# A change to a kernel

A Trainium2 kernel in Tile. Each change is traced through the code before it is run; then its result is given, and at the end why.

## The inputs

From the reference program:

~~~python
D_MODEL = 2048
BATCH = 1
SEQ = 256
DEPTH = 2
GRID_W = 64
N_MIXERS = 2
HEAD_DIM = 128
A_HEADS = 16
A_KV_HEADS = 4
ROPE_THETA = 10000.0
A_Q_BLOCK = 128
A_QKV_WIDTH = (A_HEADS + 2 * A_KV_HEADS) * HEAD_DIM
B_GROUPS = ((128, 1), (512, 4), (2048, 16))
B_HEADS_PER_GROUP = 8
B_Q_BLOCK = 64
B_WIDTH = len(B_GROUPS) * B_HEADS_PER_GROUP * HEAD_DIM
B_QKV_WIDTH = 3 * B_WIDTH
REL_BUCKETS = 32
REL_MAX_DISTANCE = 1024
D_FF = 5632
CONV_WIDTH = 3
EPS = 1e-6
NEG_INF = -1e30
N_A_LAYERS = (DEPTH + 1) // 2
N_B_LAYERS = DEPTH // 2
kernel_name = "hybrid_axial_gqa_dilated_convffn_encoder"
_drawn_inputs = setup_inputs
def setup_inputs(seed: int = 0) -> dict:
    key = jax.random.key(seed)
    ks = jax.random.split(key, 16)
    f32 = jnp.float32
    nrm = lambda k, shape, sc: jax.random.normal(k, shape, f32) * sc
    return {
        "x": jax.random.normal(ks[0], (BATCH, SEQ, D_MODEL), f32),
        "a_w_qkv": nrm(ks[1], (N_A_LAYERS, D_MODEL, A_QKV_WIDTH), D_MODEL ** -0.5),
        "a_w_o": nrm(ks[2], (N_A_LAYERS, A_HEADS * HEAD_DIM, D_MODEL), (A_HEADS * HEAD_DIM) ** -0.5),
        "a_q_gain": 1.0 + nrm(ks[3], (N_A_LAYERS, HEAD_DIM), 0.02),
        "a_k_gain": 1.0 + nrm(ks[4], (N_A_LAYERS, HEAD_DIM), 0.02),
        "b_w_qkv": nrm(ks[5], (N_B_LAYERS, D_MODEL, B_QKV_WIDTH), D_MODEL ** -0.5),
        "b_w_o": nrm(ks[6], (N_B_LAYERS, B_WIDTH, D_MODEL), B_WIDTH ** -0.5),
        "rel_bias": nrm(ks[7], (REL_BUCKETS, len(B_GROUPS) * B_HEADS_PER_GROUP), 0.5),
        "mix_norm": 1.0 + nrm(ks[8], (DEPTH, D_MODEL), 0.02),
        "ffn_norm": 1.0 + nrm(ks[9], (DEPTH, D_MODEL), 0.02),
        "w_up": nrm(ks[10], (DEPTH, D_MODEL, 2 * D_FF), D_MODEL ** -0.5),
        "conv_w": nrm(ks[11], (DEPTH, CONV_WIDTH, 2 * D_FF), CONV_WIDTH ** -0.5),
        "conv_b": nrm(ks[12], (DEPTH, 2 * D_FF), 0.01),
        "w_down": nrm(ks[13], (DEPTH, D_FF, D_MODEL), D_FF ** -0.5),
        "final_norm": 1.0 + nrm(ks[14], (D_MODEL,), 0.02),
    }
def setup_inputs(seed=0):
    import zlib
    import numpy as np
    out = dict(_drawn_inputs(seed))
    spreads = {}
    factors = {'a_q_gain': 8.0,
     'a_k_gain': 8.0,
     'mix_norm': 8.0,
     'conv_b': 5.507,
     'final_norm': 21.625,
     'ffn_norm': 4.929,
     'rel_bias': 3.565}
    for name, (base, spread) in spreads.items():
        noise = np.random.default_rng([zlib.crc32(name.encode()), seed]).standard_normal(out[name].shape)
        drawn = base * np.exp(spread * noise) if base else spread * noise
        out[name] = __import__('jax').numpy.asarray(drawn.astype(out[name].dtype))
    for name, factor in factors.items():
        out[name] = (out[name] * factor).astype(out[name].dtype)
    return out
~~~

## The kernel

This version passes the check below. Parts that the changes do not touch are left out, as marked.

~~~python
from contextlib import ExitStack
import concourse.bass as bass
import concourse.tile as tile
from concourse import mybir
from concourse._compat import with_exitstack
F32 = mybir.dt.float32
F32R = mybir.dt.float32r
AF = mybir.ActivationFunctionType
ALU = mybir.AluOpType
AX = mybir.AxisListType
P = 128
D = 2048
NT = 256
NKT = D // P
EPS = 1e-6
NPAIR = 11
NROW = 32 * NPAIR
HALVES = ((0, 6), (6, 11))
SCALE = 128.0 ** -0.5
NRAW, NHL = 4, 4
AHEAD = 60
NWARM = 11
QC = [(q, c) for q in range(4) for c in range(4)]
BY_POOL, BY_ACT, BY_DVE = QC[:7], QC[7:13], QC[13:]
@with_exitstack
def tile_encoder(ctx: ExitStack, tc: tile.TileContext, x, xT, w_a, w_ao, q_gain, k_gain, w_b, w_bo,
                 rel_bias, gains, w_up, conv, w_down, final_norm, rope, ident_c, onehot, out):
    nc = tc.nc
    PS = bass.MemoryType.PSUM
    cpool = ctx.enter_context(tc.tile_pool(name="cpool", bufs=1))
    hpool = ctx.enter_context(tc.tile_pool(name="hpool", bufs=1))
    spool = ctx.enter_context(tc.tile_pool(name="spool", bufs=1))
    small = ctx.enter_context(tc.tile_pool(name="small", bufs=2))
    accp = ctx.enter_context(tc.tile_pool(name="accp", bufs=4, space=PS))
    psp = ctx.enter_context(tc.tile_pool(name="psp", bufs=4, space=PS))
    dpool = ctx.enter_context(tc.tile_pool(name="dpool", bufs=1, space=bass.MemoryType.DRAM))
    ident = cpool.tile([P, P], F32, name="ident")
    gain = cpool.tile([P, 4, NKT], F32, name="gain")
    nhalf = cpool.tile([P, 8], F32, name="nhalf")
    act0 = cpool.tile([P, 8], F32, name="act0")
# ... lines 41 to 44 left out
    h = hpool.tile([P, 2, D], F32, name="h")
    small.tile([P, 8], F32, name="space", bufs=1)
    uid = [0]
    def nm(s):
        uid[0] += 1
        return f"{s}_{uid[0]}"
    def ps_tile():
        return psp.tile([P, 512], F32, tag="ps", name=nm("ps"))
    turn = [0]
    def copy(o, i):
        turn[0] ^= 1
        if turn[0]:
            nc.scalar.activation(o, i, AF.Copy)
        else:
            nc.vector.tensor_copy(o, i)
    pending, spare, beside = [], [], []
    def start(gen):
        if next(gen, StopIteration) is not StopIteration:
            pending.append(gen)
    def step(mid=False):
        if mid:
            beside[:] = [g for g in beside if next(g, StopIteration) is not StopIteration]
            return
        while pending:
            if next(pending[0], StopIteration) is not StopIteration:
                return
            pending.pop(0)
        if spare and next(spare[0], StopIteration) is StopIteration:
            spare.pop(0)
    def drain(keep=0):
        while len(pending) > keep or beside:
            step(True)
            if len(pending) > keep:
                step()
    extra, count = [None], [0]
    def raw_tile():
        count[0] += 1
        if extra[0] and count[0] % 3 == 0:
            pool, tags = extra[0]
            tags.append(tags.pop(0))
            return pool.tile([P, 2, 512], F32, tag=tags[0], name=nm("raw"), bufs=2 if len(tags) == 1 else 1)
        return spool.tile([P, 2, 512], F32, tag="raw", name=nm("raw"), bufs=NRAW)
    def of_m(x, m):
        return x[m] if isinstance(x, tuple) else x[:, m * P:(m + 1) * P]
    def feed(accs, lhs, kg, wap, first, last, by_m=False, pieces=1, mid=None, begun=()):
        raws, w = [], 2048 // pieces
        for i in range(max(pieces, 2)):
            if pieces < 4 or i % 2 == 0:
                raws.append(raw_tile())
            w = min(w, 1024)
            r = raws[-1].rearrange("p a c -> p (a c)")
            k = i % 2 if pieces == 4 else 0
            nc.sync.dma_start(r[:, k * w:(k + 1) * w], wap[:, i * w:(i + 1) * w])
            if mid is not None:
                mid(i)
        def mms(order):
            for m, kt in order:
                (wh, wl), j = hls[kt // 2], kt % 2
                xh, xl = lhs[4 * kg + kt][:2]
                st, sp = first and kt == 0 and m not in begun, last and kt == 3
                xh, xl = of_m(xh, m), of_m(xl, m)
                nc.tensor.matmul(accs[m], xh, wh[:, j, :], start=st, stop=False)
                nc.tensor.matmul(accs[m], xh, wl[:, j, :], start=False, stop=False)
                nc.tensor.matmul(accs[m], xl, wh[:, j, :], start=False, stop=sp)
        hls = []
        for s in range(2):
            wh = spool.tile([P, 2, 512], F32R, tag="wh", name=nm("wh"), bufs=NHL)
            wl = spool.tile([P, 2, 512], F32R, tag="wl", name=nm("wl"), bufs=NHL)
            r = raws[s]
            with tc.high_priority(offset=AHEAD):
                for i in range(max(pieces // 2, 1)):
                    c = slice(i, i + 1) if pieces == 4 else slice(0, 2)
                    nc.scalar.activation(wh[:, c], r[:, c], AF.Copy)
                    nc.vector.tensor_tensor(wl[:, c], r[:, c], wh[:, c].bitcast(F32), ALU.subtract)
            hls.append((wh, wl))
            if not by_m:
                for kt in (2 * s, 2 * s + 1):
                    mms([(m, kt) for m in range(2)])
                    step(kt % 2 == 0)
        if by_m:
            mms([(m, kt) for m in range(2) for kt in range(4)])
    def new_acc():
        return [accp.tile([P, 512], F32, tag="acc", name=nm("acc")) for _ in range(2)]
    def project(w, n, lhs, kgs, by_m=False):
        accs = new_acc()
        for i, kg in enumerate(kgs):
            end = i == len(kgs) - 1
            feed(accs, lhs, kg, w[n, kg], i == 0, end, by_m and end)
        return accs
    def fast_unit(acc, pick, wap0, wap1, begun, end, spot):
        def load(wap, i):
            r = raw_tile()
            nc.sync.dma_start(r.rearrange("p a c -> p (a c)"), wap[:, i * 1024:(i + 1) * 1024])
            return r
        b11, b21, b22, b12 = load(wap0, 0), load(wap0, 1), load(wap1, 1), load(wap1, 0)
        t1, t2, t4 = (spot(i) for i in range(3))
        sums = {3: (t1, b11, b12), 5: (b12, b12, b22), 7: (t2, t1, b22), 6: (t4, t2, b21)}
        for i, (q, r) in enumerate(((1, b11), (2, b21), (3, b22), (5, t1), (7, b12), (6, t2), (4, t4))):
            wh = spool.tile([P, 2, 512], F32R, tag="wh", name=nm("wh"), bufs=NHL)
            wl = spool.tile([P, 2, 512], F32R, tag="wl", name=nm("wl"), bufs=NHL)
            with tc.high_priority(offset=AHEAD):
                if q in sums:
                    nc.vector.tensor_tensor(*sums[q], ALU.add)
                nc.scalar.activation(wh, r, AF.Copy)
                nc.vector.tensor_tensor(wl, r, wh.bitcast(F32), ALU.subtract)
            xh, xl = pick[q]
            for j in range(2):
                st = q not in begun and j == 0
                sp = q in end and j == 1
                nc.tensor.matmul(acc[q], xh[:, j], wh[:, j], start=st, stop=False)
                nc.tensor.matmul(acc[q], xh[:, j], wl[:, j], start=False, stop=False)
                nc.tensor.matmul(acc[q], xl[:, j], wh[:, j], start=False, stop=sp)
            begun.add(q)
            step(i % 2 == 0)
    def fold(acc, n0, n1, one, two):
        def hs(m, n):
            return h[:, m, n * 512:(n + 1) * 512]
        tt = nc.vector.tensor_tensor
        a, v, w, c = one[:, 0], one[:, 1], two[:, 0], two[:, 1]
        nc.scalar.activation(a, acc[1], AF.Copy)
        yield
        tt(v, acc[6], a, ALU.subtract)
        tt(w, acc[7], v, ALU.add)
        yield
        tt(c, acc[5], v, ALU.add)
        tt(v, acc[5], w, ALU.add)
        yield
        tt(hs(0, n0), hs(0, n0), a, ALU.add)
        tt(hs(1, n0), hs(1, n0), w, ALU.subtract)
        yield
        tt(hs(0, n1), hs(0, n1), c, ALU.add)
        tt(hs(1, n1), hs(1, n1), v, ALU.add)
    def pair(wd, ns, lhs, order, spot, folds, post, hurry=0, ready=None):
        (a2, a4), (a3, a8) = new_acc(), new_acc()
        acc, begun = {2: a2, 3: a3, 4: a4, 8: a8}, set()
        sides = [a2, a4], [a3, a8]
        fasts = [kg for kg, side in order if side is None]
        added = []
        def finish(side):
            add_residual(sides[side], ns[side])
            added.append(side)
        def closing():
            yield from fold(acc, *ns, *folds())
            for side in range(2 if post else 0):
                yield
                while side not in added:
                    yield
                post(ns[side])
        for i, (kg, side) in enumerate(order):
# ... lines 194 to 221 left out
    def project_last(w, n, lhs, kgs, first_done, last_done):
        accs = new_acc()
        for i, kg in enumerate(kgs[:-2]):
            feed(accs, lhs, kg, w[n, kg], i == 0, False)
        tail = []
        for kg in kgs[-2:]:
            hls = []
            for i in range(2):
                raw = raw_tile()
                wh, wl = (spool.tile([P, 2, 512], F32R, tag=t, name=nm(t), bufs=NHL) for t in ("wh", "wl"))
# ... lines 232 to 236 left out
            tail.append((kg, hls))
        def mms(o, m, cols, kg, hls, first, last):
            for kt in range(4):
                (wh, wl), j = hls[kt // 2], kt % 2
                xh, xl = lhs[4 * kg + kt][:2]
                xh, xl = of_m(xh, m), of_m(xl, m)
                nc.tensor.matmul(o, xh, wh[:, j, cols], start=first and kt == 0, stop=False)
                nc.tensor.matmul(o, xh, wl[:, j, cols], start=False, stop=False)
                nc.tensor.matmul(o, xl, wh[:, j, cols], start=False, stop=last and kt == 3)
        for i, (kg, hls) in enumerate(tail):
# ... lines 247 to 254 left out
        last_done(accs[1], parts)
    def project2(w, n0, n1, lhs, kgs, late, first_done, hook=None, cuts=(), drained=()):
        a0, a1 = new_acc(), new_acc()
        cuts = (0, *cuts, len(kgs) - late, len(kgs))
        for c0, c1 in zip(cuts, cuts[1:]):
            part, end = range(c0, c1), c1 == len(kgs)
            if end:
                drain()
                for gen in drained:
                    start(gen())
            for accs, n in ((a0, n0), (a1, n1)):
                for i in part:
                    kg = kgs[i]
                    mid = hook and hook(n == n0, kg)
                    feed(accs, lhs, kg, w[n, kg], i == 0, i == len(kgs) - 1,
                         pieces=4 if hook and i < 2 else 2 if hook else 1, mid=mid)
                if end and n == n0:
                    first_done(a0)
        return a1
    def split_in_order(hi, lo, src):
        tc.keep_in_program_order(nc.scalar.activation(hi, src, AF.Copy))
        tc.keep_in_program_order(nc.vector.tensor_tensor(lo, src, hi.bitcast(F32), ALU.subtract))
    def split(hi, lo, src):
        if lo is None:
            copy(hi, src)
            return
        nc.scalar.activation(hi, src, AF.Copy)
        nc.vector.tensor_tensor(lo, src, hi.bitcast(F32), ALU.subtract)
    def split_scaled(hi, lo, src, sc):
        nc.scalar.activation(hi, src, AF.Copy, scale=sc)
        if lo is None:
            return
        nc.vector.scalar_tensor_tensor(lo, src, sc, hi.bitcast(F32), ALU.mult, ALU.subtract)
    def mm3(o, lhsT, rhs, ls, rs, start, stop):
        (lh, ll), (rh, rl) = lhsT, rhs
        if ll is None:
            nc.tensor.matmul(o, lh[ls], rh[rs], start=start, stop=stop)
            return
        nc.tensor.matmul(o, lh[ls], rh[rs], start=start, stop=False)
        nc.tensor.matmul(o, lh[ls], rl[rs], start=False, stop=False)
        nc.tensor.matmul(o, ll[ls], rh[rs], start=False, stop=stop)
    def pair_tile(pool, shape, tag, bufs=1, whole=False):
        if whole:
            return pool.tile(shape, F32, tag=tag + "h", name=nm(tag), bufs=bufs), None
        return tuple(pool.tile(shape, F32R, tag=tag + c, name=nm(tag + c), bufs=bufs) for c in "hl")
    def new_hT(kt):
        t = hpool.tile([P, 2 * NT], F32R, tag=f"x{kt}", name=nm("xh"))
        return t[:, :NT], t[:, NT:], t
    def pair_slot(kt, shape, dt=F32, name="pr"):
        return hpool.tile(shape, dt, tag=f"a{kt // 2}", name=nm(name))
    def new_slots(kts):
        slots = {}
        for kt in kts[::2]:
            t = slots["t", kt] = pair_slot(kt, [P, 4, NT], F32R, "a")
            for j in range(2):
                slots[kt + j] = t[:, 2 * j], t[:, 2 * j + 1]
        return slots
    def sumsq_cols(ss, n, junk):
        for m in range(2):
            nc.scalar.activation(junk(), h[:, m, n * 512:(n + 1) * 512], AF.Square,
                                 accum_out=ss[:, m, n:n + 1])
    def quad_tile(pool, tag, bufs=1):
        return pool.tile([P, 4, 8, 32], F32, tag=tag, name=nm("quad"), bufs=bufs)
    def wide_tile(pool, tag, bufs=1):
        return pool.tile([P, 8, P], F32, tag=tag, name=nm("wide"), bufs=bufs)
    def quad_T(quad, at, src):
        nc.vector.transpose(quad[:, :, at, :], src.rearrange("p (x c t) -> p c x t", c=4, t=32))
    def quad_move(o, quad, qcs=QC):
        for q, c in qcs:
            nc.gpsimd.tensor_copy(o[32 * c:32 * c + 32, :, 32 * q:32 * q + 32],
                                  quad[32 * q:32 * q + 32, c])
    def block_T(o, s, b, g):
        rows, cols = slice(32 * g, 32 * g + 32), slice(32 * b, 32 * b + 32)
        nc.vector.transpose(o[cols].rearrange("p a (m t) -> p a m t", m=2)[:, :, :, rows],
                            s[rows].rearrange("p m (a c) -> p a m c", c=P)[:, :, :, cols])
    next_space = [None]
    def quad_place(o, quad, i0, i1):
        for i in range(i0, i1):
            q, c = QC[i]
            dst, src = o[32 * c:32 * c + 32, :, 32 * q:32 * q + 32], quad[32 * q:32 * q + 32, c]
            if i % 2:
                nc.scalar.activation(dst, src, AF.Copy)
            else:
                nc.gpsimd.tensor_copy(dst, src)
    def late_transpose(hT, n, g, pool, tag, new_quad):
        def put(kt, src):
            hT[kt] = new_hT(kt)
            split_scaled(*hT[kt][:2], src, gain[:, g, kt:kt + 1])
# ... lines 343 to 375 left out
    def rsqrt_mean(dst, ss, n, eps=EPS):
        w = ss.shape[-1]
        ms = small.tile([P, w], F32, tag="ms", name=nm("ms"))
        nc.vector.tensor_scalar(ms, ss, 1.0 / n, eps, op0=ALU.mult, op1=ALU.add)
        nc.gpsimd.tensor_tensor(dst, ms, nhalf[:, :w], ALU.pow)
    warm = spool.tile([P, 2, 512], F32R, tag="wl", name="warm", bufs=NHL)
    nc.vector.memset(warm[:, 0, :].bitcast(F32), 0.0)
    wps = ps_tile()
    for _ in range(NWARM):
        nc.tensor.matmul(wps, warm[:, 0, :P], warm[:, 0, :], start=True, stop=True)
    def finish_rstd(ss):
        tot = small.tile([P, 2], F32, tag="tot", name=nm("tot"))
        nc.vector.tensor_reduce(tot, ss, axis=AX.X, op=ALU.add)
        rstd = small.tile([P, 2], F32, tag="rstd", name=nm("rstd"))
        rsqrt_mean(rstd, tot, D)
        return rstd
    def add_residual(accs, n):
        for m in range(2):
            hs = h[:, m, n * 512:(n + 1) * 512]
            nc.vector.tensor_tensor(hs, accs[m], hs, ALU.add)
    def new_ss():
        return small.tile([P, 2, 4], F32, tag="ss", name=nm("ss"))
    def junk_of(pool):
        return lambda: pool.tile([P, 512], F32, tag="junk", name=nm("junk"))
    def load_taps(l):
        cr = spool.tile([P, 3, P], F32, tag="cr", name=nm("cr"), bufs=1)
        cw = spool.tile([P, NROW], F32, tag="cw", name=nm("cw"), bufs=1)
# ... lines 403 to 405 left out
        def turn():
            yield
            t = ps_tile()
            for a in range(3):
                w = min(P, NROW - a * P)
                nc.tensor.transpose(t[:, a * P:a * P + w], cr[:w, a, :], ident[:w, :w])
            nc.vector.tensor_copy(cw, t[:, :NROW])
        return cw, turn()
    def evac_scaled(pool, accs, rstd, bufs=2):
        o = pool.tile([P, 2, 512], F32, tag="stg", name=nm("stg"), bufs=bufs)
        for m in range(2):
            nc.scalar.activation(o[:, m, :], accs[m], AF.Copy, scale=rstd[:, m:m + 1])
        return o
    def ffn(l, hT, ss_in, cw, g_next, last, side=None):
        with tc.tile_pool(name=nm("fpool"), bufs=1) as fp:
# ... lines 421 to 423 left out
            wide_tile(fp, "cv")
            fp.tile([P, 6, 2, P], F32R, tag="sx", name=nm("sx"), bufs=2)
# ... lines 426 to 428 left out
            part = small.tile([P, 2], F32, tag="part", name=nm("part"), bufs=1)
            hTn, ss = {}, new_ss()
            fins = []
            def fin(c0, c1):
                return fins[c0 // 512][:, c0 % 512:(c1 - 1) % 512 + 1]
            def load_fin():
                for n in range(4):
                    fins.append(hpool.tile([P, 512], F32, tag=f"x{n}", name=nm("fin")))
                    nc.gpsimd.dma_start(fins[n], final_norm[n * 512:(n + 1) * 512].partition_broadcast(P))
            def tap(n, j, i):
                k = 16 * n + 4 * (0, 2, 1, 3)[i] + j
                return cw[:, k:k + 1]
            def u_tile(i):
                return fp.tile([P, 4 * 2 * 129], F32, tag=f"u{i}", name=nm("u"))
            us = []
            def spot(i):
                return u_tile(i)[:, :1024].rearrange("p (a c) -> p a c", a=2)
            def folds():
                return [fp.tile([P, 2, 512], F32, tag=t, name=nm("fold")) for t in ("stg", "st")]
            def new_us():
                us[:] = [u_tile(i).rearrange("p (j m t) -> p j m t", j=4, m=2) for i in range(3)]
                for u in us:
                    nc.gpsimd.memset(u[:, :, 0, P:], 0.0)
            def halves(v):
                return v.rearrange("p (m t) -> p m t", m=2)
            def conv(blk):
# ... lines 455 to 461 left out
                for j in range(4):
# ... lines 463 to 466 left out
                    if j == 1:
                        yield
            def turned(s, u, by_act=False):
                quad = quad_tile(fp, "quad", 2)
                for m in range(2):
                    quad_T(quad, slice(m, 8, 2), s[:, m])
                for i, (q, c) in enumerate(QC):
                    o = u[32 * c:32 * c + 32, :, :, 32 * q:32 * q + 32]
                    src = quad[32 * q:32 * q + 32, c].rearrange("p (j m) t -> p j m t", m=2)
                    if i % 2 == 0 or not by_act:
                        nc.gpsimd.tensor_copy(o, src)
                    else:
                        nc.scalar.activation(o, src, AF.Copy)
            def gate_gen(accs, blk, value):
                s = evac_scaled(fp, accs, rstd, 1)
                yield
                if value is None:
                    turned(s, blk[1])
                    return
                yield from product(value)
                with tc.issue_after(value[4].pop()):
                    turned(s, blk[1])
            def product(value, eng=nc.gpsimd):
                n, u, cv, cg, made, _, _ = value
                yield from conv((n, u, cv))
                made.append(eng.tensor_tensor(cv, cg, cv, ALU.mult).ins)
            def value_gen(accs, blk, gate, last):
                s = evac_scaled(fp, accs, rstd, 1)
                yield
                turned(s, blk[1], blk[0] - NPAIR in (HALVES[0][1] - 1, NPAIR - 1))
                for _ in range(1 if last else 4):
                    yield
                yield from conv(gate)
                nc.scalar.activation(gate[2], gate[2], AF.Silu)
                if last is not None:
                    yield
                    yield from act_split(last)
            def act_split(value):
                slots, k0 = value[5:]
                cv = value[2]
                if k0 // 4 in fast:
                    slots[-1 - k0 // 4], *parts = combined(cv, k0)
                    if hf == 1:
                        plain_too(k0, 20 + 2 * fast.index(k0 // 4), *parts)
                    ready.add(k0 // 4)
                    yield
                    return
                for j in range(4):
                    hi, lo = slots[k0 + j]
                    tc.keep_in_program_order(nc.scalar.activation(hi, cv[:, j, :], AF.Copy))
                    nc.vector.tensor_tensor(lo, cv[:, j, :], hi.bitcast(F32), ALU.subtract)
                    if j == 1:
                        yield
                ready.add(k0 // 4)
            def combined(cv, k0):
                v = cv.rearrange("p (b j) (m t) -> p b j m t", b=2, m=2)
                st = fp.tile([P, 4, 2, P], F32, tag="st", name=nm("st"))
                a11, a21, a12, a22 = v[:, 0, :, 0], v[:, 0, :, 1], v[:, 1, :, 0], v[:, 1, :, 1]
                for o, x, y in ((0, a21, a22), (2, a21, a11), (1, a11, st[:, 0]), (3, a12, st[:, 1])):
                    nc.vector.tensor_tensor(st[:, o], x, y, ALU.subtract)
                own = [pair_slot(k0 + 2 * i, [P, 4, 2, P], F32R, "s") for i in range(2)]
                sx = fp.tile([P, 6, 2, P], F32R, tag="sx", name=nm("sx"), bufs=2)
                hA, lA, hB, lB = sx[:, 0:2], sx[:, 2:4], sx[:, 4], sx[:, 5]
                split_in_order(*own, st)
                split_in_order(hA, lA, v[:, :, :, 0])
                split_in_order(hB, lB, a22)
# ... lines 533 to 535 left out
                return pick, v, sx
            def plain_too(k0, spot, v, sx):
                c = pair_slot(spot, [P, 2, 2, P], F32R, "c")
                split_in_order(c[:, 0], c[:, 1], v[:, 0, :, 1])
                for kt in range(4):
                    b, j = divmod(kt, 2)
                    one = (sx[:, 4, j], sx[:, 5, j]) if b else (c[:, 0, j], c[:, 1, j])
                    slots[k0 + kt] = (sx[:, b, j], one[0]), (sx[:, 2 + b, j], one[1])
            def flush(value):
                yield
                yield from product(value, nc.vector)
                ready.add("u")
                yield
                yield
                yield from act_split(value)
            def next_u():
                us.append(us.pop(0))
                return us[0]
            kgs = list(range(4))
            ready = set()
            for hf, (p0, p1) in enumerate(HALVES):
                slots = {}
                ready.clear()
                new_us()
                fast = (1, 2)
                last_value = None
                for p in range(p0, p1):
                    k0 = 4 * (p - p0)
                    slots.update(new_slots(range(k0, k0 + 4)))
                    cg = fp.tile([P, 4, NT], F32, tag="cg", name=nm("cg"))
                    cv = fp.tile([P, 4, NT], F32, tag="cv", name=nm("cv"))
                    gate, value = (p, next_u(), cg), (NPAIR + p, next_u(), cv, cg, [], slots, k0)
                    def gate_done(accs, gate=gate, last_value=last_value):
                        start(gate_gen(accs, gate, last_value))
                    if p == 0:
                        va = project2(w_up[l], 0, NPAIR, hT, kgs, 1, gate_done)
                    else:
                        gate_done(project(w_up[l], p, hT, kgs))
                        va = project(w_up[l], NPAIR + p, hT, kgs)
                    start(value_gen(va, value, gate, last_value))
                    last_value = value
                    if p == 1 and side is not None:
                        spare.append(side())
                start(flush(last_value))
                def post(n):
                    if hf == 1 and last:
                        for m in range(2):
                            hs = h[:, m, n * 512:(n + 1) * 512]
                            nc.scalar.activation(junk(), hs, AF.Square, accum_out=ss[:, m, n:n + 1])
                            nc.gpsimd.tensor_tensor(hs, hs, fin(n * 512, (n + 1) * 512), ALU.mult)
                        if n == 2:
                            nc.vector.tensor_reduce(part, ss[:, :, :3], axis=AX.X, op=ALU.add)
                            nc.vector.tensor_scalar(part, part, 1.0 / D, EPS, op0=ALU.mult, op1=ALU.add)
                    elif hf == 1:
                        sumsq_cols(ss, n, junk)
                        start(late_transpose(hTn, n, g_next, fp, "cg", lambda: quad_tile(fp, "quad", 2)))
                def done(accs, n):
                    add_residual(accs, n)
                    post(n)
                def square_into(hs, sc):
                    nc.vector.scalar_tensor_tensor(junk()[:, :hs.shape[-1]], hs, 1.0, hs, ALU.mult, ALU.mult,
                                                   accum_out=sc)
                def root(sc, base):
                    ms = small.tile([P, 1], F32, tag="ms", name=nm("ms"))
                    nc.vector.tensor_scalar(ms, sc, 1.0 / D, base, op0=ALU.mult, op1=ALU.add)
                    r = small.tile([P, 1], F32, tag="rstd", name=nm("rstd"))
                    nc.gpsimd.tensor_tensor(r, ms, nhalf[:, :1], ALU.pow)
                    return r
                outv = out.rearrange("(p m) c -> m p c", m=2)
                def put(m, c0, c1, how, r):
                    hs = h[:, m, c0:c1]
                    if how == "fin":
                        nc.vector.scalar_tensor_tensor(hs, hs, r, fin(c0, c1), ALU.mult, ALU.mult)
                    elif how == "act":
                        nc.scalar.activation(hs, hs, AF.Copy, scale=r)
                    else:
                        nc.vector.tensor_scalar(hs, hs, r, None, op0=ALU.mult)
                def send(m, c0, c1, eng):
                    eng.dma_start(outv[m, :, c0:c1], h[:, m, c0:c1])
                def first_out(acc):
                    hs = h[:, 0, 1536:]
                    nc.vector.tensor_tensor(hs, acc, hs, ALU.add)
                    square_into(hs, ss[:, 0, 3:4])
                    r = root(ss[:, 0, 3:4], part[:, 0:1])
                    put(0, 1536, 2048, "fin", r)
                    put(0, 0, 1024, "act", r)
                    put(0, 1024, 1536, "act", r)
                    send(0, 0, 1024, nc.sync)
                    send(0, 1024, 2048, nc.sync)
                def last_out(acc, parts):
                    hs = h[:, 1, 1536:]
                    nc.vector.tensor_tensor(hs, acc, hs, ALU.add)
                    s2 = small.tile([P, 2], F32, tag="s2", name=nm("s2"), bufs=1)
# ... lines 629 to 631 left out
                    base = small.tile([P, 1], F32, tag="base", name=nm("base"), bufs=1)
                    nc.vector.tensor_scalar(base, s2[:, 0:1], 1.0 / D, part[:, 1:2], op0=ALU.mult, op1=ALU.add)
                    nc.gpsimd.tensor_tensor(ha, ha, fin(1536, 1536 + NT), ALU.mult)
                    nc.vector.tensor_tensor(hb, parts[1], hb, ALU.add)
                    square_into(hb, s2[:, 1:2])
                    r = root(s2[:, 1:2], base)
# ... lines 638 to 641 left out
                    put(1, 1024, 1536 + NT, "dve", r)
                    send(1, 1024, 1536, nc.sync)
                    put(1, 1536 + NT, 2048, "fin", r)
                    send(1, 1536, 2048, nc.sync)
                np_ = p1 - p0
                wd = w_down[l][:, p0:p1]
                extra[0] = fp, ["raw2"]
                if last and hf == 1:
                    load_fin()
                rest = [kg for kg in range(np_) if kg not in fast]
                both = {kg: [(kg, 0), (kg, 1)] for kg in rest}
                f0, f1 = ([(kg, None)] for kg in fast)
                if hf == 0:
                    for ns in (0, 1), (2, 3):
                        pair(wd, ns, slots, both[0] + both[3] + [(4, 0)] + f0 + [(4, 1), (5, 0)] + f1 + [(5, 1)], spot, folds,
                             None, 3 * (ns[0] == 0), ready)
                    continue
                accs = new_acc()
                for kg in range(np_):
                    while kg not in ready:
                        step()
                    feed(accs, slots, kg, wd[0, kg], kg == 0, kg == np_ - 1)
                    for _ in range(3):
                        if pending:
# ... lines 666 to 680 left out
        return hTn, ss
    def out_proj(w, slots, kgs, late, g_next, junk, pool, tag, new_quad, cuts=(), units=None):
        hTn, ss = {}, new_ss()
        def post(n):
            sumsq_cols(ss, n, junk)
            start(late_transpose(hTn, n, g_next, pool, tag, new_quad))
        def done(accs, n):
            add_residual(accs, n)
            post(n)
# ... lines 690 to 704 left out
        return hTn, ss
    def recombined(kg, slots, own, tmp):
        (hi0, lo0), (hi1, lo1) = ([slots["t", kt][:, o::2, :] for o in range(2)] for kt in (4 * kg, 4 * kg + 2))
        r, st = tmp(), tmp()
        for b, (hi, lo) in enumerate(((hi0, lo0), (hi1, lo1))):
# ... lines 710 to 713 left out
        a11, a21, a12, a22 = v[:, 0, :, 0], v[:, 0, :, 1], v[:, 1, :, 0], v[:, 1, :, 1]
# ... lines 715 to 719 left out
        hi, lo = own(kg)
        split_in_order(hi, lo, st)
        hi, lo = (t.rearrange("p i (j t) -> p i j t", j=2) for t in (hi, lo))
        pick = {1: (hi0[:, :, :P], lo0[:, :, :P]), 2: (hi1[:, :, :P], lo1[:, :, :P]), 4: (hi1[:, :, P:], lo1[:, :, P:])}
# ... lines 724 to 726 left out
    def evac_split(pool, accs, rstd, whole=None):
        hi, lo = pair_tile(pool, [P, 2, 512], "v") if whole is None else (whole, None)
        for m in range(2):
            split_scaled(hi[:, m, :], lo if lo is None else lo[:, m, :], accs[m], rstd[:, m:m + 1])
        return hi, lo
# ... lines 732 to 744 left out
    def heads_T_dve(o, s, pool, tag):
        hi, lo = o
        t = hi if lo is None else pool.tile([P, 4, NT], F32, tag=tag, name=nm("tT"))
        for b in range(4):
            if b:
                yield
            for g in range(4):
                block_T(t, s, b, g)
        if lo is not None:
            split(hi, lo, t)
    def mixer_a():
        with tc.tile_pool(name="apool", bufs=1) as ap:
# ... lines 757 to 759 left out
            rp = ap.tile([P, 2, 2, P], F32, tag="pTh", name="rp", bufs=4)
            gbs = ap.tile([P, 4, P], F32, tag="pTl", name="gbs", bufs=4)
            tabs = {}
            rstd = []
            def tables():
                nc.sync.dma_start(rp, rope)
                for i, (nme, g) in enumerate((("k", k_gain), ("q", q_gain))):
                    gb = gbs[:, i, :]
                    nc.sync.dma_start(gb, g.partition_broadcast(P))
                    ct = ap.tile([P, 2, P], F32, name="ct_" + nme)
                    st = ap.tile([P, 2, P], F32, name="st_" + nme)
# ... lines 771 to 778 left out
            def load_xT(n):
                xt = ap.tile([P, 4, NT], F32, tag=("qTh", "qTl", "vh", "vl")[n], name=nm("xt"))
                def load(j0, j1):
                    nc.sync.dma_start(xt[:, j0:j1, :], xT[:, 4 * n + j0:4 * n + j1, :])
                def prep(j):
                    kt = 4 * n + j
                    hT[kt] = new_hT(kt)
                    split_scaled(*hT[kt][:2], xt[:, j, :], gain[:, 0, kt:kt + 1])
# ... lines 787 to 792 left out
                def mid(i):
                    if i < 3:
                        load(i + 1, i + 2)
                    prep(i)
                return mid
            def load_x(n):
                nc.sync.dma_start(h[:, :, n * 512:(n + 1) * 512],
                                  x[:, n * 512:(n + 1) * 512].rearrange("(p m) c -> p m c", m=2))
                sumsq_cols(ss_in, n, junk)
# ... lines 802 to 815 left out
            def qk_post(accs, which, keep, scale=1.0, spread=False):
                s = evac_scaled(ap, accs, rstd[0], 1)
                ct, st = tabs[which]
                ssq = small.tile([P, 8], F32, tag="ssq", name=nm("ssq"))
                r = small.tile([P, 8], F32, tag="rqk", name=nm("rqk"), bufs=3)
                ro = ap.tile([P, 2, 512], F32, tag="ro", name=nm("ro"))
                t2 = ap.tile([P, 2, 512], F32, tag="t2", name=nm("t2"))
# ... lines 823 to 848 left out
            def k_gen(accs):
                keep = []
                yield from qk_post(accs, "k", keep)
                ro, rk = keep
                yield
                for m in range(2):
                    kv = ro[:, m, :].rearrange("p (a c) -> p a c", a=4)
                    nc.vector.tensor_tensor(kv, kv, rk[:, 4 * m:4 * m + 4, None].to_broadcast([P, 4, P]),
                                            ALU.mult)
                yield
                yield from heads_T_dve(kT, ro, ap, "t2")
# ... lines 860 to 863 left out
            def attend(g, accs):
                keep = []
                yield from qk_post(accs, "q", keep, SCALE, g > 0)
                ro, rq = keep
                rqv = rq.rearrange("p (m a) -> p m a", m=2)
                qT = pair_tile(ap, [P, 4, NT], "qT")
                yield
                beside.append(weigh(g, ro, rq, rqv, qT))
            def weigh(g, ro, rq, rqv, qT):
# ... lines 873 to 875 left out
                for i in range(4):
# ... lines 877 to 881 left out
                    mx = small.tile([P, 2], F32, tag="mx", name=nm("mx"), bufs=3)
# ... lines 883 to 888 left out
                    l = small.tile([P, 2], F32, tag="l", name=nm("l"), bufs=3)
# ... lines 890 to 919 left out
            def new_pT():
                return pair_tile(ap, [P, 4, P], "pT", 4)
            def turn_pair(i, prs):
                quad = pair_slot(16 + i, [P, 4, 8, 32], name="quad")
                for j in range(2):
                    yield
                    quad_T(quad, slice(4 * j, 4 * j + 4), prs[j].rearrange("p m c -> p (m c)"))
                return quad
            def by_transfer(g, i, prs):
                quad = yield from turn_pair(i, prs)
                there = dpool.tile([P, 4, 256], F32, tag="there", name=nm("there"), bufs=3)
# ... lines 931 to 942 left out
                def pTs():
                    for j in range(2):
                        pT = new_pT()
                        split_in_order(*(t.rearrange("p x (q t) -> p q x t", q=4) for t in pT),
                                       o[:, :, 4 * j:4 * j + 4, :])
                        yield pT
                yield from times_v(g, i, pTs())
            def by_copies(g, i, prs):
                quad = yield from turn_pair(i, prs)
                o = pair_slot(20 + i, [P, 8, P], name="wide")
                quad_move(o, quad)
                for _ in range(3):
                    yield
                def pTs():
                    for j in range(2):
                        pT = new_pT()
                        split_in_order(*pT, o[:, 4 * j:4 * j + 4])
                        yield pT
                yield from times_v(g, i, pTs())
            def by_identity(g, i, prs):
                def pTs():
                    for j in range(2):
                        t = ps_tile().rearrange("p (x c) -> p x c", c=P)
                        for m in range(2):
                            for kt in range(2):
                                nc.tensor.transpose(t[:, 2 * m + kt, :], prs[j][:, m, kt * P:(kt + 1) * P], ident)
                        pT = new_pT()
                        split(*pT, t)
                        yield pT
                yield
                yield
                yield from times_v(g, i, pTs())
            for g in range(4):
                start(attend(g, project(w_a, g, hT, kgs)))
            return *out_proj(w_ao, slots, kgs, 1, 1, junk, ap, "t2",
                             lambda: pair_slot(16, [P, 4, 8, 32], name="quad"), (2,)), cw
    scr = dpool.tile([24, 1024], F32, name="scr")
    def bias_lines():
        oc, oh, ln = (pair_slot(kt, [P, 1024], dt, t) for kt, t, dt in ((18, "oc", F32), (20, "oh", F32R), (22, "ln", F32)))
        nc.gpsimd.dma_start(oc, onehot)
        rb = small.tile([P, 24], F32, name="rb", bufs=1)
        nc.gpsimd.memset(rb, 0.0)
        nc.gpsimd.memset(rb[32:33, :], -1e30)
        nc.gpsimd.dma_start(rb[:32, :], rel_bias)
        nc.gpsimd.tensor_copy(oh, oc)
        rh, rl = (small.tile([P, 24], F32R, name=t, bufs=1) for t in ("rh", "rl"))
        nc.gpsimd.tensor_copy(rh, rb)
        nc.gpsimd.tensor_tensor(rl, rb, rh.bitcast(F32), ALU.subtract)
        for c in range(2):
            for _ in range(2):
                yield
            t = ps_tile()
            for part in (rh, rl):
                nc.tensor.matmul(t[:24, :], part, oh[:, c * 512:(c + 1) * 512], start=part is rh, stop=part is rl)
            nc.vector.tensor_copy(ln[:24, (1 - c) * 512:(2 - c) * 512][:, ::-1], t[:24, :])
        yield
        nc.gpsimd.dma_start(scr, ln[:24, :])
    def mixer_b(hT, ss_in):
        with tc.tile_pool(name="bpool", bufs=1) as bp:
# ... lines 1002 to 1008 left out
            btg = bp.tile([P, 2, 4, P], F32, tag="btg", name="btg")
            def lines(first, start, n=4):
                return bass.AP(tensor=scr.tensor, offset=scr.offset + first * 1024 + start - (P - 1),
                               ap=[[1, P], [1024, n], [1, P]])
            def biases(hf, g):
                if g == 0:
                    bt0 = [bp.tile([P, 2, 2, NT], F32, tag=f"e{n}", name=nm("bt0")) for n in range(2)]
# ... lines 1016 to 1028 left out
            for hf in range(2):
                nmx = small.tile([P, 3, 8], F32, tag="nmx", name=nm("nmx"))
                lsum = small.tile([P, 3, 8], F32, tag="lsum", name=nm("lsum"))
                nmv = nmx.rearrange("p g (m a) -> p g m a", m=2)
                probs = []
                e = small.tile([P, 3, 8], F32, tag="e", name=nm("e"))
                def k_gen(accs, kT):
                    ks = evac_scaled(bp, accs, rstd)
                    yield
                    yield
                    yield from heads_T_dve(kT, ks, bp, "vl")
                def s_gen(g, accs, kT, bts, nmx=nmx, lsum=lsum, nmv=nmv, probs=probs, e=e):
# ... lines 1041 to 1045 left out
                    W = NT if g == 0 else P
                    for i in range(4):
# ... lines 1048 to 1053 left out
                        lg = bp.tile([P, 2, NT], F32, tag="lg", name=nm("lg"), bufs=2)
# ... lines 1055 to 1075 left out
                    mn = small.tile([P, 8], F32, tag="mn", name=nm("mn"))
# ... lines 1077 to 1086 left out
                def value_stage(hf=hf, probs=probs, e=e, vs=vs):
                    turned, pTs, outs = {}, {}, {}
                    def turn_heads(quad, n, heads, first):
                        for i in heads:
                            if n < 2:
# ... lines 1092 to 1102 left out
                    def place(quad, n):
                        o = wide_tile(bp, ("kTh", "kTl", "qTh", "qTl")[n])
                        if hf == 1 and n > 1:
                            quad_place(o, quad, 0, 16)
                        else:
                            quad_move(o, quad)
                        if n < 2:
                            for i in range(2):
                                turned[0, 2 * n + i] = o[:, 4 * i:4 * i + 4].rearrange("p x c -> p (x c)")
                        else:
                            for i in range(4):
                                turned[n - 1, i] = o[:, 2 * i:2 * i + 2].rearrange("p x c -> p (x c)")
                    def new_quad():
                        return quad_tile(bp, "stg", 2)
                    def round_head(i):
                        both = bp.tile([P, 2, 2 * NT], F32R, tag="pT", name=nm("pT"), bufs=2)
                        pTs[i] = hi, lo = both[:, 0], both[:, 1]
                        src = turned.pop((0, i))
                        tc.keep_in_program_order(nc.scalar.activation(hi, src, AF.Copy))
                        nc.vector.tensor_tensor(lo, src, hi.bitcast(F32), ALU.subtract)
# ... lines 1123 to 1177 left out
                v12 = [bp.tile([P, 2, 512], F32, tag=f"e{n}", name=nm("v12")) for n in range(2)]
                for g in range(3):
                    accs = project(w_b, 6 * g + 4 + hf, hT, kgs)
                    vs[g] = evac_split(bp, accs, rstd, v12[g - 1] if g else None)
                    if g == 0:
                        start(value_stage())
            def own(kg):
                return pair_tile(bp, [P, 4, NT], "qT" if kg else "kT")
            def tmp():
                return bp.tile([P, 4, NT], F32, tag="pT", name=nm("tmp"), bufs=2)
            def spot(i):
                t = ("vh", 1) if i == 0 else ("pT", 2)
                return bp.tile([P, 2, 512], F32, tag=t[0], name=nm("sum"), bufs=t[1])
            def folds():
                return [bp.tile([P, 2, 512], F32, tag=t, name=nm("fold")) for t in ("btg", "vh")]
            return *out_proj(w_bo, slots, [0, 2, 4, 1, 3, 5], 3, 3, junk, bp, "vl", lambda: quad_tile(bp, "stg", 2),
                             (), ((0, 2), own, tmp, spot, folds, (bp, ["e0", "e1"]))), cw
    hT, ss, cw = mixer_a()
    hT, ss = ffn(0, hT, ss, cw, 2, False, bias_lines)
    hT, ss, cw = mixer_b(hT, ss)
    ffn(1, hT, ss, cw, None, True)
def _bucket(rel):
    import numpy as np
    nb, exact = 16, 8
    n = np.abs(rel)
    nf = np.maximum(n, 1).astype(np.float32)
    big = exact + (np.log(nf / np.float32(exact)) / np.float32(np.log(1024 / exact))
                   * np.float32(nb - exact)).astype(np.int32)
    big = np.minimum(big, nb - 1)
    return np.where(rel > 0, nb, 0) + np.where(n < exact, n, big)
# ... lines 1208 to 1218 left out
    oh = np.zeros((P, 1024), np.float32)
# ... lines 1220 to 1227 left out
    return rope, np.eye(P, dtype=np.float32), oh
def _pack(w):
    k, n = w.shape
    return w.reshape(k // 512, 4, P, n // 512, 512).transpose(3, 0, 2, 1, 4).reshape(n // 512, k // 512, P, 2048)
def kernel(**inputs):
# ... lines 1233 to 1237 left out
    rope, eye, oh = _constants()
# ... lines 1239 to 1263 left out
    for name, v in ins:
        v = np.ascontiguousarray(v)
        arrays[f"in_{name}_dram"] = v
        args.append(nc.dram_tensor(f"in_{name}_dram", v.shape, mybir.dt.from_np(v.dtype), kind="ExternalInput").ap())
    args.append(nc.dram_tensor("out_0_dram", (NT, D), F32, kind="ExternalOutput").ap())
# ... lines 1269 to 1273 left out
~~~

## The check

Each version is built for the chip and then run in the instruction-level simulator with its race detector on. The run must end, and the outputs must be finite and agree with the reference within bounds. A version can fail by a data race, a semaphore race, a deadlock, NaN or inf, wrong values, a read of memory that it has not written, or a refusal by the build. The simulator fills memory that was never written with NaN and refuses most reads of bytes that still belong to an earlier tile. Tile gives a tile its slot at its first write; tiles of one tag take their slots in the order in which the code first writes them, while other ready work may be reordered; a deadlock over slots is found when the kernel is built.

## Change 1, to the kernel above

~~~diff
--- before.py
+++ after.py
@@ -1,4 +1,5 @@
 from contextlib import ExitStack
+from functools import partial
 import concourse.bass as bass
 import concourse.tile as tile
 from concourse import mybir
@@ -19,6 +20,8 @@
 SCALE = 128.0 ** -0.5
 NRAW, NHL = 4, 4
 AHEAD = 60
+UP = 1, 4, 6, 7, 10
+UP_ORDER = (1, 0), (2, 0), (3, 0), (1, 1), (0, None), (2, 1), (3, 1)
 NWARM = 11
 QC = [(q, c) for q in range(4) for c in range(4)]
 BY_POOL, BY_ACT, BY_DVE = QC[:7], QC[7:13], QC[13:]
@@ -137,7 +140,7 @@
             nc.sync.dma_start(r.rearrange("p a c -> p (a c)"), wap[:, i * 1024:(i + 1) * 1024])
             return r
         b11, b21, b22, b12 = load(wap0, 0), load(wap0, 1), load(wap1, 1), load(wap1, 0)
-        t1, t2, t4 = (spot(i) for i in range(3))
+        t1, t2, t4 = (b11, b22, b21) if spot is None else (spot(i) for i in range(3))
         sums = {3: (t1, b11, b12), 5: (b12, b12, b22), 7: (t2, t1, b22), 6: (t4, t2, b21)}
         for i, (q, r) in enumerate(((1, b11), (2, b21), (3, b22), (5, t1), (7, b12), (6, t2), (4, t4))):
             wh = spool.tile([P, 2, 512], F32R, tag="wh", name=nm("wh"), bufs=NHL)
@@ -151,9 +154,10 @@
             for j in range(2):
                 st = q not in begun and j == 0
                 sp = q in end and j == 1
-                nc.tensor.matmul(acc[q], xh[:, j], wh[:, j], start=st, stop=False)
-                nc.tensor.matmul(acc[q], xh[:, j], wl[:, j], start=False, stop=False)
-                nc.tensor.matmul(acc[q], xl[:, j], wh[:, j], start=False, stop=sp)
+                a, b = (x[j] if isinstance(x, tuple) else x[:, j] for x in (xh, xl))
+                nc.tensor.matmul(acc[q], a, wh[:, j], start=st, stop=False)
+                nc.tensor.matmul(acc[q], a, wl[:, j], start=False, stop=False)
+                nc.tensor.matmul(acc[q], b, wh[:, j], start=False, stop=sp)
             begun.add(q)
             step(i % 2 == 0)
     def fold(acc, n0, n1, one, two):
@@ -511,6 +515,7 @@
                     ready.add(k0 // 4)
                     yield
                     return
+                slots.update(new_slots(range(k0, k0 + 4)))
                 for j in range(4):
                     hi, lo = slots[k0 + j]
                     tc.keep_in_program_order(nc.scalar.activation(hi, cv[:, j, :], AF.Copy))
@@ -551,8 +556,63 @@
             def next_u():
                 us.append(us.pop(0))
                 return us[0]
+            picks = {}
+            def sums(kg, at, r, st):
+                hts = [hT[4 * kg + j][:2] for j in range(4)]
+                for j, (hi, lo) in enumerate(hts):
+                    nc.vector.tensor_tensor(r[:, j], hi.bitcast(F32), lo.bitcast(F32), ALU.add)
+                    if j == 1:
+                        yield
+                v = r.rearrange("p (b j) (m t) -> p b j m t", b=2, m=2)
+                st = st.rearrange("p i (j t) -> p i j t", j=2)
+                a11, a21, a12, a22 = v[:, 0, :, 0], v[:, 0, :, 1], v[:, 1, :, 0], v[:, 1, :, 1]
+                yield
+                for o, x, y in ((0, a21, a22), (2, a21, a11), (1, a11, st[:, 0]), (3, a12, st[:, 1])):
+                    nc.vector.tensor_tensor(st[:, o], x, y, ALU.subtract)
+                yield
+                own = [pair_slot(at + 2 * i, [P, 4, 2, P], F32R, "s") for i in range(2)]
+                split_in_order(*own, st)
+                pick = {q: tuple(tuple(hts[b + j][i][:, m * P:(m + 1) * P] for j in range(2)) for i in range(2))
+                        for q, b, m in ((1, 0, 0), (2, 2, 0), (4, 2, 1))}
+                for q, i in ((5, 0), (6, 1), (7, 2), (3, 3)):
+                    pick[q] = own[0][:, i], own[1][:, i]
+                picks[kg] = pick
+            def up_pair(p, order, gate_done):
+                (a2, a4), (a3, a8) = new_acc(), new_acc()
+                acc, begun = {2: a2, 3: a3, 4: a4, 8: a8}, set()
+                sides, ns = ((a2, a4), (a3, a8)), (p, NPAIR + p)
+                tt = nc.vector.tensor_tensor
+                for i, (kg, side) in enumerate(order):
+                    later = {s for _, s in order[i + 1:]}
+                    if side is None:
+                        acc.update({q: ps_tile() for q in (1, 5, 6, 7)})
+                        end = [q for q, s in ((1, None), (5, None), (6, None), (7, None), (2, 0), (4, 0), (3, 1))
+                               if not later & {None, s}]
+                        fast_unit(acc, picks[kg], *(w_up[l][n, kg] for n in ns), begun, end, None)
+                    else:
+                        mine = ((2, 4), (3, 8))[side]
+                        feed(sides[side], hT, kg, w_up[l][ns[side], kg], not begun.issuperset(mine),
+                             not later & {side, None}, begun=[m for m in range(2) if mine[m] in begun])
+                        begun.update(mine)
+                    if 0 in begun or not begun >= {1, 2} or later & {0, None}:
+                        continue
+                    begun.add(0)
+                    a, t = junk(), fp.tile([P, 2, 512], F32, tag="st", name=nm("fold"))
+                    v, w = t[:, 0], t[:, 1]
+                    nc.scalar.activation(a, acc[1], AF.Copy)
+                    tt(v, acc[6], a, ALU.subtract)
+                    tt(w, acc[7], v, ALU.add)
+                    tt(a2, a2, a, ALU.add)
+                    tt(a4, a4, w, ALU.subtract)
+                    gate_done((a2, a4))
+                    tt(v, acc[5], v, ALU.add)
+                    tt(w, acc[5], w, ALU.add)
+                tt(a3, a3, v, ALU.add)
+                tt(a8, a8, w, ALU.add)
+                return a3, a8
             kgs = list(range(4))
             ready = set()
+            extra[0] = fp, ["raw2"]
             for hf, (p0, p1) in enumerate(HALVES):
                 slots = {}
                 ready.clear()
@@ -561,14 +621,18 @@
                 last_value = None
                 for p in range(p0, p1):
                     k0 = 4 * (p - p0)
-                    slots.update(new_slots(range(k0, k0 + 4)))
                     cg = fp.tile([P, 4, NT], F32, tag="cg", name=nm("cg"))
                     cv = fp.tile([P, 4, NT], F32, tag="cv", name=nm("cv"))
                     gate, value = (p, next_u(), cg), (NPAIR + p, next_u(), cv, cg, [], slots, k0)
                     def gate_done(accs, gate=gate, last_value=last_value):
                         start(gate_gen(accs, gate, last_value))
+                    first = partial(sums, 0, (20, 16)[hf], cg, cv)
+                    if p == p0 and hf == 1:
+                        start(first())
                     if p == 0:
-                        va = project2(w_up[l], 0, NPAIR, hT, kgs, 1, gate_done)
+                        va = project2(w_up[l], 0, NPAIR, hT, kgs, 1, gate_done, None, (), [first])
+                    elif p in UP:
+                        va = up_pair(p, UP_ORDER, gate_done)
                     else:
                         gate_done(project(w_up[l], p, hT, kgs))
                         va = project(w_up[l], NPAIR + p, hT, kgs)
@@ -645,7 +709,6 @@
                     send(1, 1536, 2048, nc.sync)
                 np_ = p1 - p0
                 wd = w_down[l][:, p0:p1]
-                extra[0] = fp, ["raw2"]
                 if last and hf == 1:
                     load_fin()
                 rest = [kg for kg in range(np_) if kg not in fast]
@@ -978,7 +1041,7 @@
                              lambda: pair_slot(16, [P, 4, 8, 32], name="quad"), (2,)), cw
     scr = dpool.tile([24, 1024], F32, name="scr")
     def bias_lines():
-        oc, oh, ln = (pair_slot(kt, [P, 1024], dt, t) for kt, t, dt in ((18, "oc", F32), (20, "oh", F32R), (22, "ln", F32)))
+        oc, oh, ln = (pair_slot(kt, [P, 1024], dt, t) for kt, t, dt in ((14, "oc", F32), (16, "oh", F32R), (18, "ln", F32)))
         nc.gpsimd.dma_start(oc, onehot)
         rb = small.tile([P, 24], F32, name="rb", bufs=1)
         nc.gpsimd.memset(rb, 0.0)
~~~

### Trace

1. Hunks in order.
 - `partial`, `UP`, `UP_ORDER`: constants only.
 - `fast_unit`: with `spot is None`, the sums go in place into raw tiles `b11, b22, b21`.
 - `fast_unit` matmuls: `a, b` chosen from a tuple or an AP.
 - `act_split`: `new_slots` moved here, hpool tags `a{k0//2}` and the next one.
 - `picks`, `sums`, `up_pair`: use `cg`, `cv`, `junk`, `st`, hpool tags a10/a11 or a8/a9, four `acc` and four `ps` banks.
 - `extra[0]` moved to the start of `ffn`, tag `raw2`.
 - Call sites for `first`, `project2(..., [first])`, `up_pair`.
 - `bias_lines`: slots 18,20,22 become 14,16,18, that is a7,a8,a9.

2. In-place sums. Does any raw lose a value too early? The order is q=1 (b11), 2 (b21), 3 (b22), 5, 7, 6, 4. At q=3, b11 becomes b11+b12, and b11 was split at q=1. At q=5, b12 becomes b12+b22. At q=7, b22 becomes t1+b22, after its split at q=3 and its read at q=5. At q=6, b21 becomes t2+b21, after its split at q=2. Every overwrite follows the last read in program order, and Tile tracks write-after-read, so `high_priority` cannot cross it.

3. Algebra. `st` holds s0=a21-a22, s2=a21-a11, s1=a11-s0, s3=a12-s1. `pick` maps 5→s0, 6→s1, 7→s2, 3→s3, 1→a11, 2→a12, 4→a22.
 - C11 = M1+M2: `tt(a2, a2, a)`.
 - C21 = M4-(M7+M6-M1): the b11 coefficient is a22-s1+a11 = a21, b12 and b22 cancel, b21 gives a22.
 - C12 = M3+M5+M6-M1: b12 gives s0+s1 = a11, b22 gives s3+s1 = a12, b11 gives 0.
 - C22 = M5+M7+M6-M1: b12 gives a21, b22 gives a22.
 
 `w` is subtracted from `a4` before `tt(w, acc[5], w, ...)` changes it. The gate receives (a2,a4), rows 0 and 1 of column n0; the value receives (a3,a8). The values agree.

4. Accumulation flags over `UP_ORDER`. (1,0): begun is empty, so a2 and a4 start. (2,0), (3,0): superset, no start. (3,0) has later={1,None}, so no stop. (1,1): a3 and a8 start. (0,None): q=2,3,4 are in begun and do not start; q=1,5,6,7 start. With later={1}, `end` contains 1,5,6,7,2,4 and not 3. (3,1) stops a3 and a8. The fold condition holds at i=4 only, because `begun.add(0)` blocks the later trips. Each group has its own bank, so the PSUM page's warning about two groups' first flags in one bank does not arise.

5. Operand legality. `tt(a2, a2, a)`, `tt(v, acc[6], a)` and `tt(a3, a3, v)` have one PSUM input and one SBUF input, given that `junk()` is SBUF; its binding is in a left-out line, though `junk_of(pool)` and `square_into` fit that. The Trainium skill's PSUM page allows VectorE at most one PSUM tensor input and 4-byte writes; these are F32. Tuple elements are `hT` slices [128,128] in F32R, and `own[0][:, i][:, j]` is also [128,128] in F32R. Legal.

6. Is `picks[0]` set before it is read? Hf 0: `drained` starts `sums` after `drain()`, with all of `hT` made. It needs three advances; the feed of kg 3 for a0 gives two steps, and the next feed finishes it. p=1 comes later. Hf 1: p=6 starts `first()`, perhaps behind `closing` of the second `pair`. `fold` has four yields, so if it stood there four steps would end it, the fourth would fall through to `sums`, and steps 5 and 6 would set the pick. Four feeds precede the fast unit, giving eight steps. The start of `closing` is in left-out lines, but the printed counts leave two steps.

7. Slots a8 to a11. Hf 0 keeps `own` in a10,a11; their next writer is k0=20 (p=5), in `flush`, after the last use at p=4. Hf 1 uses a8,a9 because `plain_too` takes 20 and 22; the next writer k0=16 belongs to p=10, also in `flush`, after its own `up_pair`. Hf 0's kg 4 matmuls, which read a8,a9, are emitted before p=6. The order of first writes matches the lifetimes.

8. `bias_lines` in a7,a8,a9: could p=3's `act_split` write a7 first? That runs in p=4. At p=2, `value_gen` of p=1 takes six steps of the first project's eight, and the spare advances from the sixth. Six advances end `bias_lines`; they all fall inside p=2, unless left-out lines of `conv` yield more, and several spare steps remain. The order holds, and its `ps` tiles do not meet `up_pair`.

9. Tag `st`, one slot, held by `t` from the fold to the final `tt(a8, a8, w, ...)`. If `combined` emitted its `st` in that window, it would have to wait until `t` is released. `combined` runs for values 1 and 2 (p=3, p=4) and 7 and 8 (p=9, p=10). At p=4 and p=10 it is the fifth step, inside feed (3,0); the fast unit comes after eight steps. The window stays clear, and `closing`'s `st` at p=6 is done by step 4.

10. Tag `stg`, one slot. The value's evacuation needs the gate's `turned` emitted before it. After `gate_done`, feeds (2,1) and (3,1) give four steps; `gate_gen` needs three, or one where `value is None`. Before `gate_done`, the previous `value_gen` has run `turned` at its first step. No cycle.

11. PSUM slots. `up_pair` takes all four `acc`; the previous ones are freed by evacuations run at `start`, or at p=6 by `add_residual`. Four `ps` tiles: `closing` at p=6 has read `acc[5]` by step 3, before the fast unit. Both sets fit.

12. `cg`, `cv` as scratch. At p=0 and p=6 `sums` writes all of `r` and `st` before reading them, and `own` splits `st`. `conv(gate)` and `product` write these tiles later in FIFO order. The old `cv` of hf 0 is read in `act_split` before `ready` lets the pair go on.

13. `act_split` with late `new_slots`: `slots[k0 + j]` exists before the loop, and feeds in hf 1 wait on `ready`. Fast kgs lose their placeholder tiles, which printed code never writes; hf 1 gets its entries from `plain_too`, and hf 0 uses `slots[-1-kg]`. The inside of `pair` is partly left out.

14. `raw2` now from p=0. The tag already lives in `fp`, so no space is added. Its first write may wait for space of the closed mixer pool while late transposes are pending; they do not depend on these feeds, and the scheduler may advance other ready work. No printed line makes a cycle. Four raws held by `fast_unit` fit in four `raw` plus two `raw2`.

15. Weighing: no fault followed to the end. The riskiest new access is the `st` tile held across (2,1) and (3,1); `UP = 1, 4, 6, 7, 10` together with eight steps before the fast unit closes it. The residual risk is a slot cycle through left-out yields or `raw2` at p=0. The forecast is that the version passes.

Verdict before the run: it passes the check (chance of passing: 77 in 100).

### Result

The version passed the check.

## Why change 1 passed

A near version deadlocked:

~~~text
DeadlockException: Deadlock detected!
Tile oh_708_3537 (needed by I-3544, InstTensorCopy from kernel.py::1050) is waiting for a slot of tag 'a10' of pool 'hpool' (bufs=1); all of that tag's slots are held by s_606_2951.
Tile wh_864_4428 (needed by I-4430, InstActivation from kernel.py::151) is waiting for a slot of tag 'wh' of pool 'spool' (bufs=4); all of that tag's slots are held by wh_852_4364, wh_858_4395, wh_860_4406, wh_862_4417.
Tile raw_887_4563 (needed by I-4564, InstDMACopy from kernel.py::100) is waiting for a slot of tag 'raw' of pool 'spool' (bufs=4); all of that tag's slots are held by raw_849_4358, raw_869_4450, raw_870_4452, raw_876_4496.
[cut]
~~~

From that version to this one:

~~~diff
--- before.py
+++ after.py
@@ -1042,5 +1042,5 @@
     scr = dpool.tile([24, 1024], F32, name="scr")
     def bias_lines():
-        oc, oh, ln = (pair_slot(kt, [P, 1024], dt, t) for kt, t, dt in ((18, "oc", F32), (20, "oh", F32R), (22, "ln", F32)))
+        oc, oh, ln = (pair_slot(kt, [P, 1024], dt, t) for kt, t, dt in ((14, "oc", F32), (16, "oh", F32R), (18, "ln", F32)))
         nc.gpsimd.dma_start(oc, onehot)
         rb = small.tile([P, 24], F32, name="rb", bufs=1)
~~~

The easiest break is tag sharing in `hpool`. `sums` runs during p=0 with `at` 20, and `pair_slot` uses `kt // 2`, so `own` holds a10 and a11 (one slot each) until the fast unit of p=4 reads `picks[0]` last, since `UP` holds 1 and 4 in the first half.

`bias_lines` first writes its three tiles during p=2. With 14, 16 and 18 they take a7, a8 and a9. The first-half values that take those tags later have k0 12 and 16; their `act_split` comes after p=2.

The near version differs only there: 18, 20 and 22 put `oh` on a10. The message says so: `oh_708_3537` waits for a10, "held by s_606_2951", the name `sums` gives to `own`. Its release needs matmuls of p=4, code that is emitted later. The message names the waits for `wh` and `raw` slots but not the middle of the chain.

The rule, a tile waits until its tag's slot is released, comes from the message and the `pair_slot` code.

On a chip. No chip run of this version is shown, and a pass in the simulator leaves that open.

The trace in hindsight. The forecast was right. Steps 7 and 8 decided it: a10 and a11 stay with `own` to p=4, while `bias_lines` gets a7 to a9.

Step 8 is false in "That runs in p=4": value 3 is `last_value` of the `value_gen` started at the end of p=4, so its `act_split` runs during p=5. The margin is wider than stated. Its six advances recount correctly: three in the first project, three in the second.

Step 5 rested on a guess that `junk()` is SBUF. Steps 8 and 10 rested on the left-out lines of `conv`, step 13 on those of `pair`, step 14 on scheduler freedom. The pass settles these for the check, the `raw2` doubt at p=0 included.

To carry over. To carry over: when a change keeps a tile in a one-slot tag across several loop trips, list every other user of that tag, side generators included; it is safe to place all of that user's writes and reads before the holder's first write, or its first write after the holder's last write or read, or to give it another tag whose other users meet the same condition, as here.
